# A change to a kernel

A Trainium2 kernel in raw Bass. Each change is traced through the code before it is run; then its result is given, and at the end why.

## The inputs

From the reference program:

~~~python
D_MODEL = 1024
BATCH = 1
SEQ = 512
DEPTH = 2
N_AB_LAYERS = (DEPTH + 1) // 2
N_C_LAYERS = DEPTH // 2
M_HEADS = 4
M_QK_DIM = 64
M_V_DIM = 128
M_CHUNK = 64
GATE_SOFTCAP = 15.0
G_HEADS = 4
G_K_DIM = 128
G_V_DIM = 128
G_CHUNK = 64
SHORT_CONV = 4
C_HEADS = 8
C_K_DIM = D_MODEL // C_HEADS
C_V_DIM = D_MODEL // C_HEADS
C_CHUNK = 32
D_FF = 2816
FFN_CONV = 3
EPS = 1e-6
M_QK = M_HEADS * M_QK_DIM
M_V = M_HEADS * M_V_DIM
G_QK = G_HEADS * G_K_DIM
G_V = G_HEADS * G_V_DIM
AB_SPLITS = (M_QK, M_QK, M_V, M_V, M_HEADS, M_HEADS, G_QK, G_QK, G_V, G_V, G_HEADS, G_HEADS)
AB_SPLIT_IDX = tuple(int(s) for s in np.cumsum(AB_SPLITS)[:-1])
AB_IN = sum(AB_SPLITS)
AB_MIX = M_V + G_V
C_K_TOTAL = C_HEADS * C_K_DIM
C_MIX = C_HEADS * C_V_DIM
C_IN = 2 * C_K_TOTAL + 2 * C_MIX
DEPTH_2 = 1
CHUNK = 64
HEAD_DIM = 64
POOL_WINDOWS = (2, 4, 8, 16)
POOL_WIDTH = D_MODEL // 4
POOL_GROUP = POOL_WIDTH // len(POOL_WINDOWS)
DSA_WIDTH = 3 * D_MODEL // 8
FOX_WIDTH = 3 * D_MODEL // 8
def setup_inputs(seed=0):
    out = dict(first_inputs(seed))
    for name, value in second_inputs(seed + 1).items():
        if name != "x":
            out[name + "_2"] = value
    return out
def setup_inputs(seed=0):
    import zlib
    import numpy as np
    out = dict(_drawn_inputs(seed))
    spreads = {}
    factors = {'norm_g_2': 8.0, 'pool_scale_2': 4.994, 'fox_bf_2': 3.394, 'final_g_2': 2.8}
    for name, (base, spread) in spreads.items():
        noise = np.random.default_rng([zlib.crc32(name.encode()), seed]).standard_normal(out[name].shape)
        drawn = base * np.exp(spread * noise) if base else spread * noise
        out[name] = __import__('jax').numpy.asarray(drawn.astype(out[name].dtype))
    for name, factor in factors.items():
        out[name] = (out[name] * factor).astype(out[name].dtype)
    return out
~~~

## The kernel

This version passes the check below. Parts that the changes do not touch are left out, as marked.

~~~python
from contextlib import ExitStack
import numpy as np
import concourse.bass as bass
from concourse import mybir
from concourse.alu_op_type import AluOpType as ALU
F32 = mybir.dt.float32
F32R = mybir.dt.float32r
U32 = mybir.dt.uint32
ACT = mybir.ActivationFunctionType
AX = mybir.AxisListType.X
P = 128
T = 512
NT = T // P
D = 1024
KD = D // P
# ... lines 16 to 18 left out
BIG = 1e30
# ... lines 20 to 37 left out
class Chain:
    def __init__(self, eng, sem):
        self.eng, self.sem, self.base, self.n = eng, sem, 0, 0
# ... lines 41 to 46 left out
    def end(self, steps):
        before, per_step = self.enter
# ... lines 49 to 55 left out
class Core:
    def __init__(self, nc, a):
        self.nc, self.a, self.sems, self.old = nc, a, [], []
        sb = nc.alloc_sbuf_tensor
# ... lines 60 to 75 left out
        self.w_high, self.w_split, self.proj_done = (nc.alloc_semaphore(s) for s in ("w_high", "w_split", "proj_done"))
        self.loads = [0] * 4
        self.base = self.products = 0
        self.ahead = self.split = 0
        self.ps = [nc.alloc_psum_tensor(f"bank{i}", [P, T], F32) for i in range(8)]
    def sb(self, name, shape, dtype=F32):
        return self.stack.enter_context(self.nc.sbuf_tensor(name, shape, dtype))
    def sem(self, name):
        self.sems.append(self.nc.alloc_semaphore(name))
        return self.sems[-1]
    def load(self, sp, s, tile):
        sp.dma_start(self.w[:, s, :], tile).then_inc(self.w_loaded[s], 16)
    def load_ahead(self, sp, tiles, first=0, upto=0):
        for s, tile in enumerate(tiles):
            if s >= 4:
                self.wait_split(sp, upto + s - 4)
            self.load(sp, (first + s) % 4, tile)
        self.ahead = len(tiles)
    def first_loads(self, sp, tiles, first=0):
        for s in range(self.ahead, len(tiles)):
            self.load(sp, first + s, tiles[s])
        more, self.ahead = max(self.ahead - 4, 0), 0
        return more
# ... lines 99 to 103 left out
    def split_low(self, eng, s, n, other=False):
        high, low = self.ws[s]
        if other:
            eng.wait_ge(self.w_split, self.base + n)
        eng.wait_ge(self.w_high, self.base + n + 1)
        eng.tensor_tensor(low[:, :], self.w[:, s, :], high[:, :].bitcast(F32), ALU.subtract).then_inc(self.w_split, 1)
    def wait_split(self, eng, n):
        eng.wait_ge(self.w_split, self.base + n + 1)
# ... lines 112 to 115 left out
        self.ahead = 0
    def count(self, slots, split=0, uncounted=0):
        for s, n in slots.items():
            self.loads[s] += n
        self.base += sum(slots.values())
        self.products += sum(slots.values()) - uncounted
        self.split = split
# ... lines 123 to 134 left out
    def turn(self, out, x):
        for c in range(NT):
            s = slice(c * P, (c + 1) * P)
            ins = self.nc.tensor.transpose(out[:, s], x[:, s], self.c("ident"))
        return ins
# ... lines 140 to 149 left out
    def c(self, name, lo=0, hi=None):
        at, w = CST[name]
        return self.cst[:, at + lo:at + (w if hi is None else hi)]
    def p(self, name, i, n=1):
        at, _ = COL[name]
        return self.col[:, bass.ds(at + i, n)]
class Opening:
# ... lines 157 to 160 left out
    def high(self, act, m, lo=0, hi=T):
        k = self.k
        k.nc.scalar.activation(k.uh[:, m, lo:hi], k.x[:, m, lo:hi], ACT.Copy, scale=self.gain(m)).then_inc(self.u_high, 1)
    def low(self, dve, m):
        k = self.k
        dve.wait_ge(self.u_high, m + 1 + self.extra)
        k.nc.vector.scalar_tensor_tensor(k.ul[:, m, :], k.x[:, m, :], self.gain(m), k.uh[:, m, :].bitcast(F32), ALU.mult, ALU.subtract).then_inc(self.u_low, 1)
# ... lines 168 to 220 left out
    def split_low(self, dve, j):
        self.k.split_low(dve, self.slots[j], self.tile + 4 + j)
# ... lines 223 to 312 left out
class KTiles:
    def __init__(self, k, tag, src, tiles, weights):
        self.k, self.src_tiles, self.tiles, self.weights = k, src, tiles, weights
        self.src_high, self.src_split, self.mixed = (k.sem(f"{s}_{tag}") for s in ("src_high", "src_split", "mixed"))
        self.sp2 = [(k.sb(f"src{s}_high_{tag}", [P, T], F32R), k.sb(f"src{s}_low_{tag}", [P, T], F32R)) for s in range(2)]
        self.pairs, self.split = tiles // 2, k.split
    def load(self, sp):
        k = self.k
        with sp.Fori(1, self.pairs) as i:
            for s in range(2):
                k.wait_split(sp, 2 * i - 2 + s)
                k.load(sp, 2 + s, self.weights[bass.ds((2 * i + s) * P, P), :])
# ... lines 325 to 330 left out
    def wait_tile(self, pe, n):
        self.k.wait_split(pe, n)
        pe.wait_ge(self.src_split, n + 1)
    def multiply(self, pe, free):
        k, last = self.k, self.tiles - 2
# ... lines 336 to 362 left out
        high, low = self.sp2[s]
        one = lambda x: x.rearrange("p (a t) -> p a t", a=1)
        self.k.nc.vector.tensor_tensor(one(low[:, :]), self.src_tiles[:, bass.ds(n, 1), :], one(high[:, :]).bitcast(F32), ALU.subtract).then_inc(self.src_split, 1)
    def high(self, act):
        k = self.k
        with act.Fori(1, self.pairs) as i:
            for s in range(2):
                k.wait_product(act, 2 * i + s - 2)
                k.split_high(act, 2 + s, i)
                self.src(act, 2 * i + s, s)
    def low(self, dve):
        k = self.k
        with dve.Fori(1, self.pairs) as i:
            for s in range(2):
                k.split_low(dve, 2 + s, 2 * i + s)
                self.rest(dve, 2 * i + s, s)
    def count(self, split):
        self.k.count({2: self.pairs, 3: self.pairs}, split=split, uncounted=2)
class Halves:
    def __init__(self, k, tag, weights, order, heads, ahead=(), own=()):
        self.k, self.weights, self.order, self.ahead = k, weights, order, ahead
# ... lines 384 to 386 left out
    def load(self, sp, n):
        self.k.load(sp, n % 4, self.weights[n, :, :])
# ... lines 389 to 392 left out
    def turn(self, n):
        return n + 2 if n == 7 and self.ahead else n
    def wait_tile(self, eng, n):
        eng.wait_ge(self.k.w_split, self.base + self.turn(n) + 1)
# ... lines 397 to 402 left out
    def split_low(self, eng, n, other=False):
        k, s = self.k, n % 4
        high, low = k.ws[s]
        if other:
            self.wait_tile(eng, n - 1)
        eng.wait_ge(k.w_high, self.base + self.turn(n) + 1)
        eng.tensor_tensor(low[:, :], k.w[:, s, :], high[:, :].bitcast(F32), ALU.subtract).then_inc(k.w_split, 1)
    def high(self, act, j):
        k = self.k
        k.nc.scalar.activation(self.u[j][0], k.y[:, self.order[j], :], ACT.Copy).then_inc(self.src_high, 1)
    def low(self, dve, j):
        k = self.k
        dve.wait_ge(self.src_high, j + 1)
        k.nc.vector.tensor_tensor(self.u[j][1], k.y[:, self.order[j], :], self.u[j][0].bitcast(F32), ALU.subtract).then_inc(self.src_split, 1)
    def product(self, pe, j, m):
        k, s, half = self.k, j // 2, m // 4
# ... lines 419 to 425 left out
    def tile(self, pe, n, ms):
        for j in range(2 * (n % 4), 2 * (n % 4) + 2):
            for m in ms:
                ins = self.product(pe, j, m)
        return ins
@phase
def half_out(k, tag, half, gain_post, gain_next, reload=()):
# ... lines 433 to 441 left out
    with nc.Block() as block:
# ... lines 443 to 453 left out
        def _(pe):
            for m in range(held):
                half.product(pe, KD - 1, m)
            half.tile(pe, 6, range(held, KD)).then_inc(k.proj_done, 1)
# ... lines 458 to 536 left out
def half_last(k, half, gain):
# ... lines 538 to 540 left out
    added, squared, gathered, summed, rooted, ln_done, scaled, normed, stored = (k.sem(f"{s}_two") for s in (
# ... lines 542 to 600 left out
def ffn(k, tag, layer, gain_next, ahead):
    nc, sem = k.nc, k.sem
    k.retire()
    taken, tap_done, conv_done, silu_done, mul_done, chained = (sem(f"{s}_up{tag}") for s in (
# ... lines 605 to 615 left out
    moved, squared, gathered, summed, rooted, scaled, added, ln_done = (
        sem(f"{s}_down{tag}") for s in ("moved", "squared", "gathered", "summed", "rooted", "scaled", "added", "ln_done"))
# ... lines 618 to 627 left out
    with nc.Block() as block:
# ... lines 629 to 650 left out
        def _(pe):
            k.go(first)
            def step(i, start):
                for s in range(4):
# ... lines 655 to 657 left out
                    k.project(bank(i, s)[:, :], s).then_inc(k.proj_done, 1)
# ... lines 659 to 675 left out
        def _(act):
            k.go(first)
            def high(i, s):
                k.wait_product(act, 4 * i + s - 4)
                k.split_high(act, s, i)
            def step(i):
                start, after, last = (isinstance(i, int) and i == x for x in (0, 1, n - 1))
                for s in range(4):
# ... lines 684 to 692 left out
                    act.wait_ge(taken, 4 * i + s + 1)
                    if not start:
                        act.wait_ge(mul_done, 2 * i - 1 + s // 2)
                    nc.scalar.activation(cg[:, s, :], bank(i, s)[:, :], ACT.Identity, bias=coef(4 * i + s, 3), scale=coef(4 * i + s, 2)).then_inc(tap_done, 1)
# ... lines 697 to 739 left out
        def _(dve):
            k.go(first)
            ch = Chain(dve, chained)
            def step(i):
                start, after, last = (isinstance(i, int) and i == x for x in (0, 1, n - 1))
                for s in range(4):
# ... lines 746 to 748 left out
                    nc.vector.tensor_tensor(bank(i, s)[:, :], bank(i, s)[:, :], k.rn[:, :], ALU.mult).then_inc(taken, 1)
# ... lines 750 to 809 left out
    kt.count(split=2)
HC = 8
@phase
def hgrn2(k, weights, half):
    nc = k.nc
    sem = k.sem
    sb = k.sb
    H = HC
    scale = P ** -0.5
    q, kk, v, gate = (sb(f"c_{s}", [P, T], F32) for s in ("q", "k", "v", "gate"))
    qraw, graw, vraw = (sb(f"c_{s}_raw", [P, T], F32) for s in ("q", "g", "v"))
# ... lines 821 to 825 left out
    S = sb("c_S", [P, NT - 1, P], F32)
    b_f, b_q, b_g, b_v, b_x0, b_x1, b_kv, b_o = k.ps
    b_x = [b_x0, b_x1]
    R = 4
    k.opened()
    f_taken, q_taken, g_taken, raw_ready, v_turned = (sem(f"c_{s}") for s in ("f_taken", "q_taken", "g_taken", "raw_ready", "v_turned"))
    (f_clamped, act_prep, sig_ready, ft_ready, logf_ready, g_ready, e_ready, kd_ready, qd_ready, tr_done, kdt_ready, kv_done,
     s_ready, diff_ready, lexp_ready, x_ready, lv_done, at_done, o_done, osb_ready, osq_ready, nrm_done, rs_ready, y_ready,
     ch_act, ch_dve) = (sem("c_" + s) for s in (
# ... lines 835 to 844 left out
    with nc.Block() as block:
# ... lines 846 to 859 left out
        def _(pe):
            def project(h, s, first=0, last=KD):
# ... lines 862 to 865 left out
                if last == KD:
                    ins.then_inc(k.proj_done, 1)
# ... lines 868 to 876 left out
            def mix(lo, hi):
                for n in range(lo, hi):
# ... lines 879 to 882 left out
                    if j % 2 and m == 3:
                        ins.then_inc(k.proj_done, 1)
            def core(h, nxt, first):
# ... lines 886 to 888 left out
                k.turn(b_v, vraw).then_inc(v_turned, 1)
# ... lines 890 to 943 left out
                else:
                    half.tile(pe, 4, range(5, KD))
                    pe.wait_ge(rs_ready, H)
                    half.tile(pe, 4, range(4, 5)).then_inc(k.proj_done, 1)
                    half.tile(pe, 5, range(4, KD)).then_inc(k.proj_done, 1)
# ... lines 949 to 953 left out
        def _(act):
            ch = Chain(act, ch_act)
            def high(h, s):
                k.wait_product(act, 4 * h + s - 4)
                k.split_high(act, s, h)
# ... lines 959 to 963 left out
            def step(h, nxt):
# ... lines 965 to 997 left out
                nc.scalar.activation(osb[:, :], b_o[:, :], ACT.Copy, scale=scale).then_inc(osb_ready, 1)
# ... lines 999 to 1011 left out
                act.wait_ge(y_ready, h + 1)
# ... lines 1013 to 1021 left out
        def _(pool):
            def step(h):
                for l, b in enumerate(LEVELS):
                    pool.wait_ge(lexp_ready, NL * h + l + 1)
                    if l >= R:
                        pool.wait_ge(lv_done, 8 * h + l + 2 - R)
# ... lines 1028 to 1038 left out
        def _(dve):
            ch = Chain(dve, ch_dve)
            def diff(h, l):
# ... lines 1042 to 1044 left out
                if l >= R:
                    dve.wait_ge(x_ready, NL * h + l + 1 - R)
                nc.vector.tensor_tensor(dif[:, l % R, :].rearrange("p (n b) -> p n b", b=2 * b), g, ref, ALU.subtract).then_inc(diff_ready, 1)
            def low(h, s):
                k.split_low(dve, s, 4 * h + s)
            def take(h, s, out, done):
                k.wait_product(dve, 4 * h + s)
                nc.vector.tensor_tensor(out[:, :], k.ps[s][:, :], k.rn[:, :], ALU.mult).then_inc(done, 1)
# ... lines 1053 to 1056 left out
            def step(h, nxt):
# ... lines 1058 to 1103 left out
                nc.vector.scalar_tensor_tensor(k.y[:, bass.ds(h, 1), :].rearrange("p a t -> p (a t)"), gate[:, :], k.p("cnorm", h),
                                               k.rstd[:, :], ALU.mult, ALU.mult).then_inc(y_ready, 1)
# ... lines 1106 to 1116 left out
HA = 4
CAP = 15.0
@phase
def mlstm(k, weights, ahead):
    nc = k.nc
    sem, sb = k.sem, k.sb
# ... lines 1123 to 1126 left out
    R = sb("gate_rows", [HA, 11, T], F32)
    A = sb("decay_rate", [HA, 1], F32)
    r_i, r_f, r_a, r_b, r_sp, r_F, r_Aa, r_M, r_e, r_abs, r_G = (R[:, i, :] for i in range(11))
    acc, vraw, on, bcm = (sb(f"m_{s}", [P, T], F32) for s in "acc v_raw on M".split())
# ... lines 1131 to 1142 left out
    (raw_taken, if_ready, tanh_done, f_soft, ab_taken, a_soft, b_ready, m_rows, g_rows, m_turned, m_cols, e_ready, g_turned, spread, spread_used,
     cols_ready, cols_exp, cols_done) = (sem("ab_" + s) for s in (
         "raw_taken if_ready tanh_done f_soft ab_taken a_soft b_ready m_rows g_rows m_turned m_cols e_ready g_turned spread spread_used "
         "cols_ready cols_exp cols_done").split())
    (qk_taken, og_taken, v_taken, v_turned, v_ready, v_ones, tapped, convolved, qk_ready, og_clamped, og_ready, m_spread, bcm_ready, arg_ready, d_ready,
     d_masked, st_done, wt_ready, num_done, den_taken, squared, tot_ready, on_scaled, o_turned, y_ready, ch_act, ch_dve, ch_pool) = (sem("m_" + s) for s in (
# ... lines 1149 to 1160 left out
    with nc.Block() as block:
# ... lines 1162 to 1170 left out
        def _(pe):
            def project(h, s, lo=0, hi=KD):
# ... lines 1173 to 1183 left out
                for m in range(lo, hi):
                    ins = k.product(bank[:, :], [x[:, m * P:(m + 1) * P] for x in k.ws[s]], [x[:, m, :] for x in (k.uh, k.ul)],
                                    m == 0, m == KD - 1)
                    if m == KD - 1:
                        ins.then_inc(k.proj_done, 1)
# ... lines 1189 to 1196 left out
            def turn_v(h):
                pe.wait_ge(v_taken, h + 1)
                k.turn(b2, vraw).then_inc(v_turned, 1)
            def turn_o(h):
                pe.wait_ge(on_scaled, h + 1)
                if h:
                    pe.wait_ge(y_ready, h)
                k.turn(b4, on).then_inc(o_turned, 1)
# ... lines 1205 to 1215 left out
            def body(h):
# ... lines 1217 to 1226 left out
                if h:
                    pe.wait_ge(y_ready, h - 1)
# ... lines 1229 to 1257 left out
                for i, (kind, g) in enumerate(spreads[h]):
                    fill(2)
                    if i == 0:
                        pe.wait_ge(*((y_ready, h) if h else (cols_ready, 1)))
# ... lines 1262 to 1279 left out
        def _(act):
            ch = Chain(act, ch_act)
            def high(h, s):
                k.wait_product(act, 3 * h + s - 3)
                k.split_high(act, s, h)
# ... lines 1285 to 1354 left out
            nc.scalar.activation(r_sp, r_sp, ACT.Ln, bias=1.0).then_inc(f_soft, 1)
# ... lines 1356 to 1362 left out
            nc.scalar.activation(r_abs, r_abs, ACT.Ln, bias=1.0).then_inc(a_soft, 1)
# ... lines 1364 to 1374 left out
            def low(h, s):
                k.split_low(pool, s, 3 * h + s)
# ... lines 1377 to 1399 left out
        def _(dve):
            ch = Chain(dve, ch_dve)
            def take(h, s, out, done):
                k.wait_product(dve, 3 * h + s)
                return nc.vector.tensor_tensor(out, (b_qk(h) if s == 0 else k.ps[s])[:, :], k.rn[:, :], ALU.mult).then_inc(done, 1)
# ... lines 1405 to 1452 left out
            def out(h):
                dve.wait_ge(o_turned, h + 1)
                dve.wait_ge(og_ready, h + 1)
                nc.vector.scalar_tensor_tensor(k.y[:, h, :], ogs[h % 3], k.p("mnorm", h), b4[:, :], ALU.mult, ALU.mult).then_inc(y_ready, 1)
            def body(h):
# ... lines 1458 to 1484 left out
                if h == 0:
                    dve.wait_ge(spread_used, H)
                    last = k.bcg[:, 0, :, :].rearrange("p h (c l) -> p h c l", l=P)[:, :, :, P - 1]
# ... lines 1488 to 1529 left out
def delta(k, weights, out_tiles):
    nc = k.nc
    sem, sb = k.sem, k.sb
# ... lines 1533 to 1535 left out
    gates, ats, qds, BTs = ([sb(f"g_{s}{i}", [P, T], F32) for i in range(2)] for s in ("gate", "attn", "qd", "BT"))
# ... lines 1537 to 1539 left out
    S = sb("g_S", [P, NT - 1, P], F32)
# ... lines 1541 to 1545 left out
    (eps_set, qk_taken, v_taken, gate_taken, qk_tapped, v_tapped, qk_conv, v_conv, v_silu, gate_done, sq_ready, nrm_qk, rqk_ready, qk_ready,
     k_turned, v_turned, kdb_ready, vb_ready, kk_done, arg_ready, dec_ready, eg_ready, masked, at_ready, db_ready, qd_ready, t_ready, bt_ready,
     y_done, y_copied, z_done, w_done, nw_ready, vn_done, vn_ready, kv_done, s_ready, o_done, on_ready, on_scaled, o_turned, y_ready,
     ch_act, ch_dve, ch_pool) = (sem("g_" + s) for s in (
# ... lines 1550 to 1577 left out
    with nc.Block() as block:
        @block.sync
        def _(sp):
            more = k.first_loads(sp, [weights[s, :, :] for s in range(4)])
# ... lines 1582 to 1596 left out
        def _(pe):
            def project(s, h, lo, hi):
                for m in range(lo, hi):
# ... lines 1600 to 1611 left out
                    if m == KD - 1:
                        ins.then_inc(k.proj_done, 1)
            def turn(bank, x):
                for c in range(NT):
                    ins = nc.tensor.transpose(bank[:, cs(c)], x[:, cs(c)], k.c("ident"))
                return ins
# ... lines 1618 to 1621 left out
            def norms(h):
                bk, bq, _ = banks(h)
                pe.wait_ge(sq_ready, h + 1)
                if h > 1:
                    pe.wait_ge(y_ready, h - 1)
                nc.tensor.matmul(bq[:, :], k.c("ones"), k.sq[:, 0, :], start=True, stop=True)
                nc.tensor.matmul(bk[:, :], k.c("ones"), k.sq[:, 1, :], start=True, stop=True).then_inc(nrm_qk, 1)
            def keys(h):
# ... lines 1630 to 1635 left out
                turn(bt_, kk).then_inc(k_turned, 1)
            def turn_o(h):
# ... lines 1638 to 1642 left out
                elif h:
                    pe.wait_ge(y_ready, h)
                turn(b_out(h), on).then_inc(o_turned, 1)
# ... lines 1646 to 1692 left out
            def mix(lo, hi):
                for j, m in early_products[lo:hi]:
                    if j == 0:
                        pe.wait_ge(*((y_ready, H - 1), (at_ready, H), (vb_ready, H), (gate_taken, H))[m])
                    ins = out_tiles.product(pe, j, m)
                    if (j, m) in closing:
                        ins.then_inc(k.proj_done, 1)
            def body(h):
# ... lines 1701 to 1738 left out
                turn(b2, v).then_inc(v_turned, 1)
# ... lines 1740 to 1761 left out
            pe.wait_ge(y_ready, H)
            out_tiles.tile(pe, 4, (6,)).then_inc(k.proj_done, 1)
            out_tiles.tile(pe, 5, range(4, KD)).then_inc(k.proj_done, 1)
        @block.scalar
        def _(act):
            ch = Chain(act, ch_act)
            def high(s, h):
                if (s, h) in seq:
                    k.wait_product(act, seq[s, h - 1])
                    k.split_high(act, s, h)
# ... lines 1772 to 1877 left out
            def last_body(h):
# ... lines 1879 to 1899 left out
                act.wait_ge(y_ready, h)
# ... lines 1901 to 1910 left out
                act.wait_ge(y_ready, H)
# ... lines 1912 to 1928 left out
            def low(s, h):
                if (s, h) in seq:
                    k.split_low(pool, s, seq[s, h])
# ... lines 1932 to 1977 left out
        def _(dve):
# ... lines 1979 to 2007 left out
            def first_level(h):
                two = lambda x: x.rearrange("p (c l) -> p c l", l=P)
# ... lines 2010 to 2012 left out
                for a in range(2):
                    dve.wait_ge(y_done, t_at(h, 0, a))
                    nc.vector.tensor_tensor(two(TB[:, a, 0, :]), mask("ident", n=2), two(half(b_y[a], a)), ALU.subtract).then_inc(t_ready, 1)
# ... lines 2016 to 2031 left out
            def out(h):
                dve.wait_ge(o_turned, h + 1)
                dve.wait_ge(gate_done, h + 1)
                nc.vector.scalar_tensor_tensor(k.y[:, HA + h, :], gates[h % 2][:, :], k.p("gnorm", h), b_out(h)[:, :], ALU.mult, ALU.mult).then_inc(y_ready, 1)
            def body(h):
# ... lines 2037 to 2061 left out
                if n == H:
                    out_tiles.split_low(dve, 2)
                level(h, 6)
                mixing(4, 5, 6)
                if n == H:
                    out_tiles.split_low(dve, 3)
# ... lines 2068 to 2097 left out
    k.count({s: H for s in range(4)})
HI, DI = 8, 32
HF = 6
DH = 64
TOPK = 128
NEG = -3e38
OFF = [0, P, 3 * P, 6 * P, 10 * P]
@phase
def shared_inputs(k, weights, pool_w, ahead):
    nc = k.nc
    sem, sb = k.sem, k.sb
# ... lines 2109 to 2114 left out
    sc = k.bias
# ... lines 2116 to 2118 left out
    gate_taken, pg_taken = sem("s_gate_taken"), sem("s_pg_taken")
    (pw_loaded, pool_used, bank_free, rows_taken, ln_done, f_ready, spread, spread_used, turned, iw_ready, dots_done, relu_ready,
     relu_used, pool_ready, pool_done, ch_dve, ch_act) = (sem("s_" + s) for s in (
         "pw_loaded pool_used bank_free rows_taken ln_done f_ready spread spread_used turned iw_ready dots_done relu_ready "
         "relu_used pool_ready pool_done ch_dve ch_act").split())
    items = [(t, h) for t in range(1, NT) for h in range(HI)]
    r_f, r_n, r_F, r_w = (rows[:, i, :] for i in range(4))
    with nc.Block() as block:
        @block.sync
        def _(sp):
            sp.dma_start(pw[:, :, :], pool_w).then_inc(pw_loaded, 16)
            for s, tile in enumerate(ahead):
                k.wait_split(sp, 4 + s)
                k.load(sp, s % 4, tile)
            k.ahead = len(ahead)
        @block.tensor
        def _(pe):
            def project(lo, hi):
                for n, m in (divmod(i, KD) for i in range(lo, hi)):
# ... lines 2138 to 2140 left out
                    ins = k.project(k.ps[n % 4][:, :], n % 4, first=m, last=m + 1)
                    if m == KD - 1:
                        ins.then_inc(k.proj_done, 1)
# ... lines 2144 to 2162 left out
            for h in range(HF):
# ... lines 2164 to 2167 left out
                nc.tensor.matmul(k.ps[4 + h % 4][:, :], k.c("sel", h * P, h * P + P)[0:HF, :], r_F[0:HF, :], start=True, stop=True).then_inc(spread, 1)
# ... lines 2169 to 2175 left out
        def _(act):
            ch = Chain(act, ch_act)
            def high(n):
                if n >= 4:
                    k.wait_product(act, n - 4)
                k.split_high(act, n % 4, n // 4)
            nc.scalar.preload_act_table_set(LNEXP)
            act.wait_ge(rows_taken, 1)
            ch.link(nc.scalar.activation(r_n[0:HF], r_n[0:HF], ACT.Exp, scale=-1.0))
            nc.scalar.activation(r_n[0:HF], r_n[0:HF], ACT.Ln, bias=1.0).then_inc(ln_done, 1)
# ... lines 2186 to 2198 left out
        def _(pool):
            for n in range(6, NW + 4):
                k.split_low(pool, n % 4, n, other=n == 6)
        @block.vector
        def _(dve):
            ch = Chain(dve, ch_dve)
            def take(n, out, done=bank_free):
                k.wait_product(dve, n)
                nc.vector.tensor_tensor(out, k.ps[n % 4][:, :], k.rn[:, :], ALU.mult).then_inc(done, 1)
            take(0, raw[:, :], gate_taken)
            dve.wait_ge(gate_taken, 1)
            nc.vector.tensor_scalar(r_f[0:HF], raw[0:HF, :], k.p("foxb", 0)[0:HF], None, ALU.add)
            nc.vector.tensor_scalar(r_w, raw[32:32 + HI, :], HI ** -0.5, None, ALU.mult).then_inc(iw_ready, 1)
            dve.wait_ge(iw_ready, 1)
            ch.link(nc.vector.scalar_tensor_tensor(r_n[0:HF], r_f[0:HF], -1.0, r_f[0:HF], ALU.mult, ALU.max))
            nc.vector.tensor_scalar(r_f[0:HF], r_f[0:HF], -1.0, 0.0, ALU.mult, ALU.max).then_inc(rows_taken, 1)
# ... lines 2215 to 2221 left out
            for n, (t, h) in enumerate(items):
                dve.wait_ge(relu_ready, n + 1)
                s, r, w = sc[:, OFF[t]:OFF[t + 1]], k.ps[4 + n % 4][:, 0:(t + 1) * P], iw[:, t, h:h + 1]
# ... lines 2225 to 2229 left out
                if h == HI - 1:
                    dve.wait_ge(relu_used, n + 1)
                    ch.link(nc.vector.tensor_tensor(s[:, t * P:], s[:, t * P:], k.c("chunkdiag"), ALU.add))
                if n == 5:
                    dve.wait_ge(ln_done, 1)
                    ch.link(nc.vector.tensor_tensor(r_f[0:HF], r_f[0:HF], r_n[0:HF], ALU.add))
                    nc.vector.tensor_tensor_scan(r_F[0:HF], r_f[0:HF], r_f[0:HF], 0.0, ALU.add, ALU.max).then_inc(f_ready, 1)
# ... lines 2237 to 2243 left out
            for i in range(2):
# ... lines 2245 to 2258 left out
                for h in range(*((0, 4), (4, HF))[i]):
# ... lines 2260 to 2264 left out
    k.count({s: NW // 4 for s in range(4)}, split=4)
class Choice:
    def __init__(self, k, done):
        self.k, self.done, self.n = k, done, 0
        self.m8 = k.sb("choice_max8", [P, NT, 8], F32)
        self.steps = [(kind, t) for r in range(TOPK // 8) for kind in range(2) for t in range(1, NT)]
    def some(self, dve, n):
        nc = self.k.nc
        for kind, t in self.steps[self.n:self.n + n]:
            s, m = self.k.bias[:, OFF[t]:OFF[t + 1]], self.m8[:, t, :]
            if self.n >= NT - 1:
                dve.wait_ge(self.done, self.n - NT + 2)
            ins = nc.vector.match_replace(s, m, s, NEG) if kind else nc.vector.max(m, s)
            ins.then_inc(self.done, 1)
            self.n += 1
    def finish(self, dve):
        nc, bias = self.k.nc, self.k.bias
        self.some(dve, len(self.steps))
        dve.wait_ge(self.done, self.n)
# ... lines 2284 to 2328 stand in the diff
                for n in range(lo, hi):
                    s, m = divmod(n, KD)
                    if m == 0:
                        k.wait_split(pe, 4 * i + s)
                        pe.wait_ge(taken[s] if s < 3 else v_copied, i)
                    ins = k.project(k.ps[s][:, :], s, first=m, last=m + 1)
                    if m == KD - 1:
                        ins.then_inc(k.proj_done, 1)
            def scores(i, n):
                if n == 0:
                    pe.wait_ge(taken[0], i + 1)
                    pe.wait_ge(taken[1], i + 1)
                if i or n:
                    pe.wait_ge(logits_ready, NI * i + n)
                for a, t in items[n:n + 2]:
                    r = slice(DH * a, DH * a + DH)
                    nc.tensor.matmul(b_s[a][:, 0:(t + 1) * P], qs[i % 2][r, t * P:(t + 1) * P], ks[i % 2][r, 0:(t + 1) * P], start=True, stop=True).then_inc(st_done, 1)
            def turn(i, n):
                pe.wait_ge(p_ready, NI * i + n + 1)
                if i or n:
                    pe.wait_ge(pt_ready, NI * i + n)
                for j in range(items[n][1] + 1):
                    ins = nc.tensor.transpose(b_t[:, j * P:(j + 1) * P], L[:, n % R, j * P:(j + 1) * P], k.c("ident"))
                ins.then_inc(turned, 1)
            def values(i, n):
                a, t = items[n]
                pe.wait_ge(pt_ready, NI * i + n + 1)
                if n == 0:
                    pe.wait_ge(v_copied, i + 1)
                    if i:
                        pe.wait_ge(y_ready, i)
                for j in range(t + 1):
                    ins = nc.tensor.matmul(b_o[DH * a:DH * a + DH, t * P:(t + 1) * P], v[:, j * P + DH * a:j * P + DH * a + DH],
                                           PT[:, n % 2, j * P:(j + 1) * P], start=j == 0, stop=j == t)
                ins.then_inc(pv_done, 1)
            early_products = [(j, m) for j in (0, 1) for m in (0, 1, 2)] + [(0, 3), (1, 3)] + [(j, m) for j in range(2, KD - 1) for m in range(4)]
            def mix(lo, hi):
                for n in range(lo, min(hi, len(early_products))):
                    j, m = early_products[n]
                    if j == 0:
                        pe.wait_ge(taken[m] if m < 3 else v_copied, NP)
                    ins = half.product(pe, j, m)
# ... lines 2371 to 2377 stand in the diff
                    mix(0, 6)
                pe.wait_ge(taken[3], i + 1)
                k.turn(k.ps[3], vraw).then_inc(v_turned, 1)
                scores(i, 2)
                for n in range(NI):
                    if nxt:
                        project(i + 1, 8 + 3 * n, 11 + 3 * n)
                    else:
                        mix(6 + 3 * n, 9 + 3 * n)
                    turn(i, n)
                    if n == NI - 1 and i < NP - 1:
                        scores(i + 1, 0)
                    if n in (1, 3):
                        scores(i, n + 3)
                    if not nxt and n == NI - 1:
                        pe.wait_ge(logits_ready, NI * NP)
                        half.tile(pe, 4, (4, 5))
                    if n:
                        values(i, n - 1)
                values(i, NI - 1)
# ... lines 2398 to 2416 stand in the diff
                    nc.scalar.activation(l, l, ACT.Exp, bias=st[:, n, 0:1], accum_out=st[:, n, 1:2]).then_inc(exp_done, 1)
                def divide(n):
                    act.wait_ge(inverted, NI * i + n + 1)
                    l = L[:, n % R, 0:(items[n][1] + 1) * P]
                    nc.scalar.activation(l, l, ACT.Copy, scale=st[:, n, 2:3]).then_inc(p_ready, 1)
                def turn(n):
                    t = items[n][1]
                    act.wait_ge(turned, NI * i + n + 1)
                    if i or n >= 2:
                        act.wait_ge(pv_done, NI * i + n - 1)
                    nc.scalar.activation(PT[:, n % 2, 0:(t + 1) * P], b_t[:, 0:(t + 1) * P], ACT.Copy).then_inc(pt_ready, 1)
# ... lines 2428 to 2431 left out
                act.wait_ge(v_turned, i + 1)
                if i:
                    act.wait_ge(pv_done, NI * i)
                nc.scalar.activation(v[:, :], k.ps[3][:, :], ACT.Copy).then_inc(v_copied, 1)
                divide(1)
                act.wait_ge(taken[2], i + 1)
                if i:
# ... lines 2439 to 2453 stand in the diff
                            k.wait_product(act, 4 * NP - 1)
                        half.high(act, 4 + n // 2)
# ... lines 2456 to 2462 stand in the diff
                if end:
                    half.wait_product(act, 2)
                    half.split_high(act, 6)
# ... lines 2466 to 2482 stand in the diff
            def take(i, s):
                k.wait_product(dve, 4 * i + s)
                if i and s == 2:
                    dve.wait_ge(gate_done, i)
                if i and s == 3:
                    dve.wait_ge(v_turned, i)
                nc.vector.tensor_tensor(raws[s][i % 2][:, :], k.ps[s][:, :], k.rn[:, :], ALU.mult).then_inc(taken[s], 1)
            def invert(i, n):
                dve.wait_ge(exp_done, NI * i + n + 1)
                nc.vector.reciprocal(st[:, n, 2:3], st[:, n, 1:2]).then_inc(inverted, 1)
# ... lines 2493 to 2502 stand in the diff
                    if g >= R:
                        dve.wait_ge(turned, g + 1 - R)
                    l = L[:, n % R, 0:w]
                    if fox:
                        d = b_s[a][:, w - P:w]
                        nc.vector.tensor_tensor(d, d, k.c("causal"), ALU.add).then_inc(masked, 1)
                        dve.wait_ge(masked, g + 1)
                    b = k.fb[:, 2 * i + a, 0:w] if fox else k.bias[:, OFF[t]:OFF[t + 1]]
# ... lines 2511 to 2527 stand in the diff
                invert(i, NI - 1)
            for s in range(3):
                take(0, s)
# ... lines 2531 to 2541 stand in the diff
    tiles6 = lambda w: [w[s, :, :] for s in range(6)]
    tiles8 = lambda w: [w[s, :, :] for s in range(8)]
    rows2 = lambda w: [w[s * P:(s + 1) * P, :] for s in range(2)]
    load_inputs(k, gains(0, 0), a["ab_gate"][0, :, :], tiles6(a["m_in"]))
    with ExitStack() as s:
        k.bcg = s.enter_context(nc.sbuf_tensor("delta_bc", [P, 2, HA, T], F32))
        k.cols = s.enter_context(nc.sbuf_tensor("gate_cols", [P, 6, HA, NT], F32))
        mlstm(k, a["m_in"], tiles6(a["g_in"]))
        k.retire()
        half = Halves(k, "ab", a["ab_out"], range(KD), HA, tiles8(a["ffn_up"][0]))
        k.x_back = k.sem("x_back")
        delta(k, a["g_in"], half)
    half_out(k, "ab", half, gains(0, 1), gains(0, 2), (1, 3, 5))
    ffn(k, "0", 0, gains(1, 0), tiles8(a["c_in"]))
    half = Halves(k, "c", a["c_out"], range(KD), HC, tiles8(a["ffn_up"][1]))
    hgrn2(k, a["c_in"], half)
    half_out(k, "c", half, gains(1, 1), gains(1, 2))
    ffn(k, "1", 1, lambda m: k.p("norm2", m), tiles8(a["shared_in"]))
    with ExitStack() as s:
# ... lines 2561 to 2570 stand in the diff
    s, l = i[:, None], i[None, :]
    parts = {
        "ident": s == l,
        "ones": np.ones((P, P)),
        "upper": s <= l,
        "causal": np.where(l <= s, 0.0, -BIG),
        "chunkdiag": np.where(l < (s // 64 + 1) * 64, 0.0, -BIG),
        "levels": np.concatenate([(s // (2 * b) == l // (2 * b)) & (s // b % 2 == 0) & (l // b % 2 == 1) for b in LEVELS], 1),
# ... lines 2579 to 2607 left out
ORDER2 = (0, 1, 5, 6, 7, 2, 3, 4)
# ... lines 2609 to 2617 left out
def layout_ab(d):
    w = d["ab_w_in"][0]
    cut = lambda lo, n: w[:, lo:lo + n]
    gate = np.zeros((D, P), np.float32)
    for i, lo in enumerate((1536, 1540, 3592, 3596)):
        gate[:, 32 * i:32 * i + 4] = cut(lo, 4)
# ... lines 2624 to 2629 left out
    return {"ab_gate": tiles(gate), "m_in": tiles(np.concatenate(m, 1)), "g_in": tiles(np.concatenate(g, 1)), "ab_out": halves(d["ab_w_out"][0])}
def layout_2(d):
# ... lines 2632 to 2637 left out
    gate = np.zeros((D, P), np.float32)
    gate[:, 0:6], gate[:, 32:40] = part["ff"], part["iw"]
    shared = tiles(np.concatenate([gate] + [part["ik"]] * 4 + [part["iq"], part["pv"], part["pg"]], 1))
# ... lines 2641 to 2645 left out
    return {"shared_in": shared, "pool_w": pw, "dsa_in": pairs(("dq", "dk", "dg", "dv")), "fox_in": pairs(("fq", "fk", "fg", "fv")), "out2": halves(d["w_out_2"][0], ORDER2)}
# ... lines 2647 to 2659 left out
~~~

## The check

Each version is built for the chip and then run in the instruction-level simulator with its race detector on. The run must end, and the outputs must be finite and agree with the reference within bounds. A version can fail by a data race, a semaphore race, a deadlock, NaN or inf, wrong values, a read of memory that it has not written, or a refusal by the build. The simulator fills memory that was never written with NaN and refuses most reads of bytes that still belong to an earlier tile. The race detector takes semaphore waits and drains, with what follows from them, as order. Queue order serves between TensorE's matmuls and transposes, except in the row-tile case below; on another engine it does not order a compute instruction's write after an earlier compute instruction's read, whatever the distance. It also counts as data races, when nothing orders them, two engines on one PSUM bank and 32-partition quadrant, reads included; two matmuls from different row tiles of one tiling mode into one bank and quadrant; and two Pool instructions in which different Q7 cores both read or both write the same 16 partitions, the cores being counted from each operand's start partition. A wait on an engine's compute instruction covers its earlier compute instructions. Most reads of SBUF or PSUM bytes last written under another tensor's name are refused, padding included.

## Change 1, to the kernel above

~~~diff
--- before.py
+++ after.py
@@ -2284,45 +2284,45 @@
         nc.vector.tensor_copy(bias[:, 0:P], self.k.c("chunkdiag"))
         nc.vector.tensor_scalar(bias[:, P:OFF[4]], bias[:, P:OFF[4]], NEG / 2, -BIG, ALU.is_gt, ALU.mult)
 @phase
-def attention(k, tag, weights, y0, fox, ahead, half=None):
+def attention(k, fox_weights, dsa_weights, half):
     nc = k.nc
     sem, sb = k.sem, k.sb
-    NP, NI = HF // 2, 2 * NT
+    NF, NI = HF // 2, 2 * NT
+    NP = 2 * NF
     R = 4
     items = [(a, t) for t in reversed(range(NT)) for a in range(2)]
-    qs, ks = ([sb(f"{tag}_{s}{i}", [P, T], F32) for i in range(2)] for s in ("q", "k"))
-    v, vraw, gate, graw = (sb(f"{tag}_{s}", [P, T], F32) for s in ("v", "v_raw", "gate", "g_raw"))
-    L = sb(f"{tag}_logits", [P, R, T], F32)
-    PT = sb(f"{tag}_probsT", [P, 2, T], F32)
-    st = sb(f"{tag}_stats", [P, NI, 4], F32)
-    last = half is not None
-    taken = [sem(f"{tag}_{s}_taken") for s in ("q", "k", "g", "v")]
+    qs, ks = ([sb(f"a_{s}{i}", [P, T], F32) for i in range(2)] for s in ("q", "k"))
+    v, vraw, gate, graw = (sb(f"a_{s}", [P, T], F32) for s in ("v", "v_raw", "gate", "g_raw"))
+    L = sb("a_logits", [P, R, T], F32)
+    PT = sb("a_probsT", [P, 2, T], F32)
+    st = sb("a_stats", [P, NI, 4], F32)
+    taken = [sem(f"a_{s}_taken") for s in ("q", "k", "g", "v")]
     (v_turned, v_copied, gate_done, st_done, logits_ready, max_ready, exp_done, inverted, p_ready, turned, pt_ready, pv_done, y_ready, masked) = (
-        sem(f"{tag}_{s}") for s in (
+        sem(f"a_{s}") for s in (
             "v_turned v_copied gate_done st_done logits_ready max_ready exp_done inverted p_ready turned pt_ready pv_done y_ready masked").split())
-    choice = Choice(k, sem("choice_done")) if fox else None
+    choice = Choice(k, sem("choice_done"))
     b_s, b_t, b_o = k.ps[4:6], k.ps[6], k.ps[7]
+    def weights(i, s):
+        return fox_weights[4 * i + s, :, :] if i < NF else dsa_weights[4 * (i - NF) + s, :, :]
+    def y_tile(i):
+        return k.y[:, 5 + i if i < NF else 2 + i - NF, :]
     with nc.Block() as block:
         @block.sync
         def _(sp):
-            more = k.first_loads(sp, [weights[s, :, :] for s in range(4)])
+            more = k.first_loads(sp, [weights(0, s) for s in range(4)])
             for s in range(more, 4):
                 k.wait_split(sp, s)
-                k.load(sp, s, weights[4 + s, :, :])
+                k.load(sp, s, weights(1, s))
             for i in range(2, NP):
                 for s in range(4):
                     k.wait_split(sp, 4 * i - 4 + s)
-                    k.load(sp, s, weights[4 * i + s, :, :])
-            if not last:
-                k.wait_split(sp, 4 * NP - 1)
-                k.load_ahead(sp, ahead, 0, 4 * NP)
-            else:
-                for s in range(4):
-                    k.wait_split(sp, 4 * NP - 4 + s)
-                    half.load(sp, s)
-                for s in range(4):
-                    half.wait_tile(sp, s)
-                    half.load(sp, 4 + s)
+                    k.load(sp, s, weights(i, s))
+            for s in range(4):
+                k.wait_split(sp, 4 * NP - 4 + s)
+                half.load(sp, s)
+            for s in range(4):
+                half.wait_tile(sp, s)
+                half.load(sp, 4 + s)
         @block.tensor
         def _(pe):
             def project(i, lo, hi):
@@ -2371,7 +2371,7 @@
                     if j % 2 and m == 3:
                         ins.then_inc(k.proj_done, 1)
             def body(i):
-                nxt = i < NP - last
+                nxt = i < NP - 1
                 if nxt:
                     project(i + 1, 0, 8)
                 else:
@@ -2398,19 +2398,18 @@
             scores(0, 0)
             for i in range(NP):
                 body(i)
-            if last:
-                half.tile(pe, 4, (6,))
-                half.tile(pe, 5, (4, 5, 6))
-                pe.wait_ge(y_ready, NP)
-                half.tile(pe, 4, (7,)).then_inc(k.proj_done, 1)
-                half.tile(pe, 5, (7,)).then_inc(k.proj_done, 1)
+            half.tile(pe, 4, (6,))
+            half.tile(pe, 5, (4, 5, 6))
+            pe.wait_ge(y_ready, NP)
+            half.tile(pe, 4, (7,)).then_inc(k.proj_done, 1)
+            half.tile(pe, 5, (7,)).then_inc(k.proj_done, 1)
         @block.scalar
         def _(act):
             def high(i, s):
                 k.wait_product(act, 4 * i + s - 4)
                 k.split_high(act, s, i)
             def body(i):
-                nxt2, end = i < NP - 1, last and i == NP - 1
+                nxt2, end = i < NP - 1, i == NP - 1
                 def exp(n):
                     act.wait_ge(max_ready, NI * i + n + 1)
                     l = L[:, n % R, 0:(items[n][1] + 1) * P]
@@ -2439,15 +2438,16 @@
                     act.wait_ge(y_ready, i)
                 nc.scalar.activation(gate[:, :], graw[:, :], ACT.Silu).then_inc(gate_done, 1)
                 nc.scalar.preload_act_table_set(LNEXP)
+                turn(0)
                 for n in range(2, NI):
                     exp(n)
                     if n > 2:
                         divide(n - 1)
                     if n in (2, 3):
                         high(i + 1, n)
-                    if nxt2 and n == 6:
+                    if nxt2 and n == 4:
                         high(i + 2, 0)
-                    if last and i == 1 and n < 7:
+                    if i == NP - 2 and n < 7:
                         half.high(act, n - 2)
                     elif end and n in (2, 4):
                         if n == 2:
@@ -2456,7 +2456,8 @@
                     elif end and n >= 6:
                         half.wait_product(act, n - 6)
                         half.split_high(act, n - 2)
-                    turn(n - 2)
+                    if n > 2:
+                        turn(n - 2)
                 divide(NI - 1)
                 turn(NI - 2)
                 turn(NI - 1)
@@ -2466,17 +2467,15 @@
             high(1, 0)
             for i in range(NP):
                 body(i)
-            if last:
-                act.wait_ge(y_ready, NP)
-                half.high(act, KD - 1)
+            act.wait_ge(y_ready, NP)
+            half.high(act, KD - 1)
         @block.gpsimd
         def _(pool):
             with pool.Fori(1, NP + 1) as i:
                 for s in range(4):
                     k.split_low(pool, s, 4 * i + s)
-            if last:
-                for n in range(4, 7):
-                    half.split_low(pool, n)
+            for n in range(4, 7):
+                half.split_low(pool, n)
         @block.vector
         def _(dve):
             raws = (qs, ks, (graw, graw), (vraw, vraw))
@@ -2493,10 +2492,12 @@
             def out(i):
                 dve.wait_ge(pv_done, NI * i + NI)
                 dve.wait_ge(gate_done, i + 1)
-                nc.vector.tensor_tensor(k.y[:, i + y0, :], gate[:, :], b_o[:, :], ALU.mult).then_inc(y_ready, 1)
+                nc.vector.tensor_tensor(y_tile(i), gate[:, :], b_o[:, :], ALU.mult).then_inc(y_ready, 1)
             def body(i):
-                end = last and i == NP - 1
+                end, fox = i == NP - 1, i < NF
                 take(i, 3)
+                if i == NF:
+                    choice.finish(dve)
                 for n, (a, t) in enumerate(items):
                     w, g = (t + 1) * P, NI * i + n
                     dve.wait_ge(st_done, g + 1)
@@ -2511,17 +2512,17 @@
                     nc.vector.scalar_tensor_tensor(l, b_s[a][:, 0:w], DH ** -0.5, b, ALU.mult, ALU.add).then_inc(logits_ready, 1)
                     dve.wait_ge(logits_ready, g + 1)
                     nc.vector.tensor_reduce(st[:, n, 0:1], l, AX, ALU.max, negate=True).then_inc(max_ready, 1)
-                    if choice:
+                    if fox:
                         choice.some(dve, 2)
                     if n:
                         invert(i, n - 1)
                     if n == 1 and i:
                         out(i - 1)
-                    if choice:
+                    if fox:
                         choice.some(dve, 2)
                     if i < NP - 1 and n in (1, 3, 6):
                         take(i + 1, (1, 3, 6).index(n))
-                    if last and i == 1 and n > 2:
+                    if i == NP - 2 and n > 2:
                         half.low(dve, n - 3)
                     elif end and n in (3, 5):
                         half.low(dve, 4 + n // 2)
@@ -2531,11 +2532,8 @@
             for i in range(NP):
                 body(i)
             out(NP - 1)
-            if choice:
-                choice.finish(dve)
-            if last:
-                half.low(dve, KD - 1)
-    k.count({s: NP for s in range(4)}, split=0 if last else 4)
+            half.low(dve, KD - 1)
+    k.count({s: NP for s in range(4)})
 def program(nc, a):
     k = Core(nc, a)
     gains = lambda layer, i: lambda m: k.p("gains", (4 * layer + i) * KD + m)
@@ -2561,10 +2559,9 @@
         k.fb = s.enter_context(nc.sbuf_tensor("forget_bc", [P, HF, T], F32))
         k.bias = s.enter_context(nc.sbuf_tensor("choice_bias", [P, OFF[4]], F32))
         shared_inputs(k, a["shared_in"], a["pool_w"], tiles6(a["fox_in"]))
-        attention(k, "fox", a["fox_in"], 5, True, tiles6(a["dsa_in"]))
         own = [tuple(s.enter_context(nc.sbuf_tensor(f"mix{j}_{n}", [P, T], F32R))[:, :] for n in ("high", "low")) for j in range(5)]
-        half = Halves(k, "two", a["out2"], ORDER2, HF // 2, own=own)
-        attention(k, "dsa", a["dsa_in"], 2, False, (), half)
+        half = Halves(k, "two", a["out2"], ORDER2, HF, own=own)
+        attention(k, a["fox_in"], a["dsa_in"], half)
         half_last(k, half, lambda m: k.p("final2", m))
 def constants():
     i = np.arange(P)
~~~

### Trace

1. The diff, in order.
 - Signature: the fox and dsa phases become one; `NF = 3`, `NP = 6`. Buffers become `a_*`, and `Choice` is always built.
 - `weights(i, s)` and `y_tile(i)` pick by `i < NF`.
 - sync: loads run over 24 tiles, then eight half tiles.
 - tensor: `nxt = i < NP - 1`; the closing tiles become unconditional.
 - scalar: `turn(0)` moves ahead of the `exp` loop, `high(i + 2, 0)` moves from n == 6 to n == 4, and `half.high` runs at `i == NP - 2`.
 - gpsimd: `half.split_low` for 4 to 6 becomes unconditional.
 - vector: `y_tile(i)`; `choice.finish(dve)` moves from the phase's end into `body(NF)`; choice work runs under `fox`.
 - `k.count` covers six passes.
 - program: the `mix` tiles and `Halves(..., HF, own=own)` precede the single `attention` call.

2. Space. The old dsa phase already held `own`, `k.fb`, `k.bias` and the same attention buffers together. The addition is `choice_max8`, 4·8·4 = 128 bytes per partition. Growth is small and no sum is needed.

3. Weights on sync. Pass 0 uses tiles 0 to 3, and pass 1 uses `weights(1, s)`. Pass 3 gives `dsa_weights[0 + s]` and pass 5 gives `dsa_weights[8 + s]`. The wait before pass i is on split `4 * i - 4 + s`, the slot's previous tile. Half tiles 0 to 3 then wait on splits 20 to 23. Pool's `Fori(1, NP + 1)` splits numbers 4 to 27, so 24 to 27 are the half's first four tiles. The constructor lines that set `Halves.base` are left out. `heads` goes from 3 with three passes to 6 with six, which is the matching change.

4. Mixing indices. `ORDER2 = (0, 1, 5, 6, 7, 2, 3, 4)`. `y_tile` gives 5, 6, 7 for i = 0 to 2 and 2, 3, 4 for i = 3 to 5. At i = 4, `half.high` with n = 2 to 6 takes j = 0 to 4, hence y tiles 0, 1, 5, 6, 7. Could tile 7 be unwritten? `out(2)` runs in `body(3)`, and Activation has `act.wait_ge(y_ready, i)` with i = 4 before the Silu, which covers it. At i = 5, j = 5 and 6 read tiles 2 and 3, written by `out(3)` and `out(4)`; `y_ready >= 5` covers both. j = 7 reads tile 4 after `act.wait_ge(y_ready, NP)`. These reads are ordered.

5. Does moving `turn(0)` deadlock? It waits `turned >= 8i + 1`. PE's `turn(i, 0)` needs `p_ready >= 8i + 1` and follows `scores(i, 2)` and `project(i + 1, 8, 11)`. `scores(i, 2)` needs `logits_ready >= 8i + 2`, which Vector produces without `exp(2)`. The projection needs slot 1's split; the Activation lines just before `v_turned` that would start it are left out, as is `divide(0)`. For i > 0, `act.wait_ge(y_ready, i)` already precedes the Silu, and `out(i - 1)` depends on the previous pass's `pv_done`. No printed line closes a cycle.

6. `high(i + 2, 0)` at n == 4 waits for product `4 * (i + 2) - 4 = 4(i + 1)`, which `project(i + 1, 0, 8)` finishes at the start of PE's pass. The slot is therefore free, and the earlier position adds no unmet wait.

7. The amount of choice work. `steps` has 16·2·3 = 96 entries. Each fox body calls `choice.some(dve, 2)` twice per item: 4·8 = 32 per pass, 96 over three. In `finish`, `some` does nothing further and `dve.wait_ge(self.done, self.n)` waits for 96. The reads and replacements of `k.bias` are therefore complete before the final conversion. `masked` counts to 24 in the fox passes only, and nothing waits for more.

8. What `finish` writes and who reads it. Its last two lines are `nc.vector.tensor_copy(bias[:, 0:P], ...)` and `nc.vector.tensor_scalar(bias[:, P:OFF[4]], ..., ALU.is_gt, ALU.mult)`. Neither carries a `then_inc`. Before the change these ended the fox phase, so the phase boundary stood between them and the dsa reads. Now the reader follows in the same queue: `body(3)` runs `take(3, 3)`, `choice.finish(dve)`, then item n = 0, which is (a, t) = (0, 3).

9. Is anything waited on between that write and the first read? For i = 3, n = 0, g = 24, the lines in order are:
 - `dve.wait_ge(st_done, 25)`. PE issues that matmul in `scores(3, 0)` at the end of its `body(2)`. Its waits are `taken[0] >= 4`, `taken[1] >= 4` and `logits_ready >= 24`, all met by Vector instructions before `finish`.
 - `dve.wait_ge(turned, 24 + 1 - 4 = 21)`. This is the transpose for g = 20, again from the second pass.
 - `fox` is False, so the `masked` increment and wait, which would have ordered earlier Vector work, are skipped.
 - `b = k.bias[:, OFF[3]:OFF[4]]`, columns 768 to 1279.
 - `scalar_tensor_tensor(l, b_s[a][:, 0:w], DH ** -0.5, b, ...)` reads those columns.
 The preceding `tensor_scalar` wrote columns 128 to 1279. No wait reaches it.

10. Does queue order serve here? The Trainium skill's VectorE page says that the DRAIN between Vector instructions does not make a same-engine read after write safe, and that a stale tail was measured with no semaphore between the two. The check takes only waits and drains as order outside TensorE. The kernel's own Vector code waits in such places, as in `.then_inc(masked, 1)` followed by `dve.wait_ge(masked, g + 1)`. This pair of accesses is unordered on every schedule.

11. Later readers. From n = 0 on, `dve.wait_ge(logits_ready, g + 1)` waits for a Vector instruction issued after `finish`, and such a wait covers earlier ones. Items n = 1 onward, which include columns 0 to 127 at t = 0, are therefore ordered. The exposure is the single read at i = 3, n = 0.

12. Weighing. The loads, y indices, choice count and the moved `turn(0)` hold on the printed lines. The certain fault is the read of `k.bias` by the first dsa logits instruction directly behind the uncounted `tensor_scalar` in `finish`. No build rule is touched earlier. The forecast is that the race detector reports a write and a read of `choice_bias` on Vector with nothing between them.

Verdict before the run: it fails with a data race (chance of passing: 5 in 100).

### Result

The version failed with a data race.

~~~text
RaceCondition: Single-core race (core 0)
READ(choice_bias) without proper synchronization with prior op WRITE(choice_bias) which is DVE instruction #1516, but this READ is only synchronized with DVE instructions through #1513.
Prior Instruction I-11467 : DVE TensorScalarPtr out=[dt.float32@choice_bias_set+128:[[1280, 128], [1, 1152]]] in=[dt.float32@choice_bias_set+128:[[1280, 128], [1, 1152]], -150000000000000000000000000000000000000, -1000000000000000000000000000000] op0=AluOpType.is_gt reverse0=False op1=AluOpType.mult reverse1=False apply_transpose=False is_tensor_scalar_addr=False is_scalar_tensor_tensor=False is_tensor_tensor_scan=False negate_second_output=False 
Current Instruction I-11470 : DVE TensorScalarPtr wait:S[a_turned]>=21 out=[dt.float32@a_logits_set:[[2048, 128], [1, 512]]] in=[dt.float32@bank4_set:[[512, 128], [1, 512]], 0.125, dt.float32@choice_bias_set+768:[[1280, 128], [1, 512]]] op0=AluOpType.mult reverse0=False op1=AluOpType.add reverse1=False apply_transpose=False is_tensor_scalar_addr=False is_scalar_tensor_tensor=True is_tensor_tensor_scan=False negate_second_output=False  update:S[a_logits_ready]++1
~~~

## Trying a fix

Steps 8 to 11 found this fault: instruction #1516 is the uncounted `tensor_scalar` of `finish`, and I-11470, waiting on `a_turned` at 21, reads from column 768. A repair must count that write and wait; doing so inside `finish` also covers `tensor_copy`.

~~~diff
--- before.py
+++ after.py
@@ -2283,5 +2283,6 @@
         dve.wait_ge(self.done, self.n)
         nc.vector.tensor_copy(bias[:, 0:P], self.k.c("chunkdiag"))
-        nc.vector.tensor_scalar(bias[:, P:OFF[4]], bias[:, P:OFF[4]], NEG / 2, -BIG, ALU.is_gt, ALU.mult)
+        nc.vector.tensor_scalar(bias[:, P:OFF[4]], bias[:, P:OFF[4]], NEG / 2, -BIG, ALU.is_gt, ALU.mult).then_inc(self.done, 1)
+        dve.wait_ge(self.done, self.n + 1)
 @phase
 def attention(k, fox_weights, dsa_weights, half):
~~~

The 96 choice steps leave `done` at 96; the conversion makes it 97, and Vector waits for 97 before any dsa logits. The earlier `tensor_copy` is covered too. No later wait uses this semaphore, no space is added, and the increment depends only on earlier Vector work, so no cycle forms. The remaining risk is a second fault in passes 3 to 5, where the left-out lines matter; the printed waits look sound. Chance of passing: 88 in 100.

The patched version passed the check.

The run confirms that counting the last write of `finish` and waiting for 97 removes the race, and that no second fault shows in the check; the patched version was not run on a chip. The patch cures the fault and keeps the whole change. It gives up only the freedom of the first dsa logits instruction to start before the conversion completes. The try's "must count that write and wait" is too strict: the check would also take a drain between that write and the read as order.

## Why change 1 failed

The rule is the check's: outside TensorE only waits and drains, with what follows from them, give order, and a wait on an engine's compute instruction covers its earlier compute instructions. Before the change `finish` closed the fox `Block`, and the dsa reads stood in a separate one.

On a chip, the Trainium skill's VectorE page says DRAIN does not make such a read safe. Of its measured stale cases, the one for a tile that the previous instruction just wrote is a read of the tail alone; here the tail is read last, so actual damage is not settled (not run).

The trace in hindsight. Steps 8 to 10 decided it. One slip, in step 9: the transpose for g = 20 is said to be "again from the second pass"; 20 = 8·2 + 4, so it belongs to i = 2, the third. The finding is unaffected. Step 5 rested partly on left-out Activation lines, and step 3 on the left-out `Halves.base`. The patched version settles both doubts as far as the check reaches, since it differs from the failing one only in `finish`.

To carry over. When a write that ended one phase is moved ahead of a reader on the same engine, and that engine is not TensorE, check that a drain or a wait orders the two. The wait may stand anywhere between the write and the reader, and it must cover an increment on the write or on a later compute instruction of that engine, directly or through another engine that waited for one. A wait whose counted increments rest only on work before the write does not cover it.
